# A change to a kernel

A Trainium2 kernel in raw Bass. Each change is traced through the code before it is run; then its result is given, and at the end why.

## The inputs

From the reference program:

~~~python
D_MODEL = 2048
BATCH = 1
SEQ = 256
DEPTH = 2
N_A_LAYERS = DEPTH // 2
N_B_LAYERS = DEPTH - N_A_LAYERS
SSM_WIDTH = D_MODEL // 2
SSM_GROUP = 16
SSM_GROUPS = SSM_WIDTH // SSM_GROUP
SSM_STATE = 64
DT_MIN = 0.001
DT_MAX = 0.1
N_HEADS = 16
HEAD_DIM = 128
N_KV_HEADS = 4
HEADS_PER_KV = N_HEADS // N_KV_HEADS
ATTN_WIDTH = N_HEADS * HEAD_DIM
KV_WIDTH = N_KV_HEADS * HEAD_DIM
N_BRANCH = 3
CMP_BLOCK = 32
CMP_STRIDE = 16
SEL_BLOCK = 64
N_SELECT = 16
WINDOW = 512
Q_BLOCK = 64
B_IN_WIDTH = ATTN_WIDTH * (1 + N_BRANCH) + N_BRANCH * N_HEADS
LN_EPS = 1e-5
DEEPNORM_ALPHA = (2 * DEPTH) ** 0.25
DEEPNORM_BETA = (8 * DEPTH) ** -0.25
MASK_VALUE = -1e30
FORCE_SCORE = 1e6
DEPTH_2 = 1
DIFF_WIDTH = D_MODEL // 2
SB_WIDTH = D_MODEL - DIFF_WIDTH
DIFF_QK_DIM = 64
DIFF_V_DIM = 2 * DIFF_QK_DIM
DIFF_HEADS = DIFF_WIDTH // DIFF_V_DIM
SB_HEAD_DIM = 128
SB_HEADS = SB_WIDTH // SB_HEAD_DIM
D_FF = 4 * D_MODEL
ROPE_THETA = 500000.0
ROPE_FRACTION_DEN = 4
BLOCK_Q = 128
def setup_inputs(seed=0):
    out = dict(first_inputs(seed))
    for name, value in second_inputs(seed + 1).items():
        if name != "x":
            out[name + "_2"] = value
    return out
def setup_inputs(seed=0):
    import zlib
    import numpy as np
    out = dict(_drawn_inputs(seed))
    spreads = {}
    factors = {'a_lam_re': 64.0,
     'a_b_re': 3.596,
     'a_b_im': 3.661,
     'a_c_re': 3.674,
     'a_c_im': 3.496,
     'a_b_glu': 38.178,
     'cmp_pos_k': 61.542,
     'cmp_pos_v': 8.0,
     'lambda_q1_2': 8.0,
     'lambda_k1_2': 8.0}
    for name, (base, spread) in spreads.items():
        noise = np.random.default_rng([zlib.crc32(name.encode()), seed]).standard_normal(out[name].shape)
        drawn = base * np.exp(spread * noise) if base else spread * noise
        out[name] = jnp.asarray(drawn.astype(out[name].dtype))
    for name, factor in factors.items():
        out[name] = (out[name] * factor).astype(out[name].dtype)
    return out
~~~

## The kernel

This version passes the check below. Parts that the changes do not touch are left out, as marked.

~~~python
import math
import numpy as np
import concourse.bass as bass
from concourse import mybir
F32 = mybir.dt.float32
F32R = mybir.dt.float32r
ALU = mybir.AluOpType
ACT = mybir.ActivationFunctionType
AX_X = mybir.AxisListType.X
P = 128
TOK = 256
NT = TOK // P
DM = 2048
KT = DM // P
COLS = 512
# ... lines 16 to 33 left out
PI_B = float(np.float32(TWO_PI - PI_A - (TWO_PI - PI_A) % (2.0 ** -20)))
PI_C = float(np.float32(TWO_PI - PI_A - PI_B))
NEG = -1e30
# ... lines 37 to 43 left out
G_BOUT, G_QKV, G_WOUT, G_MLP = 32, 36, 48, 52
N_UNITS = 82
LAST_ROOT, LAST_TILE = 6, 3
OUT_ORDER = ([(c, k) for c in range(2) for k in range(6)] + [(c, k) for c in range(2) for k in (6, 7)]
             + [(c, k) for c in (2, 3) for k in range(SLOTS)])
OUT_DONE = [14, 16, 24, 32]
GLU_ORDER = [(0, 0), (0, 1), (0, 2), (1, 0), (1, 1), (0, 3), (1, 2), (1, 3)]
NATURAL = [0, 1, 2, 3, 4, None, None, None, 5, 6, 7] + [None] * 5
SQUARED = [None, 0, 1, 2, 3, None, None, None, 4, 5, 6, 7] + [None] * 4
TURN_ORDER = [(0, 0), (0, 1), (1, 0), (1, 1), (0, 2), (1, 2), (0, 3), (1, 3)]
class Steps:
    def __init__(self, eng, sem):
        self.eng, self.sem, self.base, self.n = eng, sem, 0, 0
    def inc(self, ins):
        ins.then_inc(self.sem, 1)
        self.n += 1
        return self.base + self.n
    def wait(self, value=None):
        self.eng.wait_ge(self.sem, self.base + self.n if value is None else value)
    def link(self, ins):
        self.inc(ins)
# ... lines 65 to 71 stand in the diff
CONST_W = _at
CONST_FIRST = P + 16
def constants():
    c = np.zeros((P, CONST_W), np.float32)
    def put(name, value):
        at, width = _CONST[name]
# ... lines 78 to 84 stand in the diff
    rot = np.zeros((P, P), np.float32)
    inv_freq = (np.float32(500000.0) ** (-np.arange(0, 16, 2, dtype=np.float32) / np.float32(16))).astype(np.float32)
    cos, sin = np.ones((P, TOK), np.float32), np.zeros((P, TOK), np.float32)
    pos = np.arange(TOK, dtype=np.float32)
    for d in range(P):
        if d % 64 < 8:
            rot[d + 8, d] = -1.0
        elif d % 64 < 16:
            rot[d - 8, d] = 1.0
        if d % 64 < 16:
            angle = pos * inv_freq[d % 8]
            cos[d], sin[d] = np.cos(angle), np.sin(angle)
    put("rotate", rot)
    put("cos", cos)
    put("sin", sin)
    t = np.arange(NT)[None, :, None] * P + np.arange(P)[:, None, None]
    n = np.arange(16)[None, None, :]
    valid = (n * CSTRIDE + CBLOCK - 1 <= t) & (n < NCMP)
    put("cmp_valid", valid.astype(np.float32))
    put("cmp_bias", np.where(valid, 0.0, NEG).astype(np.float32))
    put("steps", np.broadcast_to(PH * np.concatenate([np.arange(8), 8 * np.arange(8)]).astype(np.float32), (P, 16)))
    return c
def build(nc, ins, out):
    from contextlib import ExitStack
    ctx = ExitStack()
    base = 16640
    top = [base]
    def at(name, shape, dt, offset):
        return nc.alloc_sbuf_tensor_at(name, shape, dt, offset=offset)
    def sem(name):
        return ctx.enter_context(nc.semaphore(name))
    K1 = 1024
    RAW = at("raw", [P, SLOTS, 2, COLS], F32, base)
    WH = at("w_high", [P, SPLIT, 2, COLS], F32R, base + 32 * K1)
    WL = at("w_low", [P, SPLIT, 2, COLS], F32R, base + 48 * K1)
    XX = at("x_high_low", [P, KT, 2, TOK], F32R, base + 64 * K1)
    XH, XL = (XX[:, :, part, :] for part in range(2))
    X = at("x_rows", [P, NT, DM], F32, base + 96 * K1)
    HH = at("h_high", [P, KT, TOK], F32R, base + 112 * K1)
    HL = at("h_low", [P, KT, TOK], F32R, base + 128 * K1)
    placed = {}
    def region(start, limit):
        place = [start]
        def take(name, shape, dt=F32):
            size = int(np.prod(shape[1:])) * 4
            t = at(name, shape, dt, base + place[0])
            placed[name] = base + place[0]
            place[0] += (size + 31) // 32 * 32
            assert place[0] <= limit, (name, place[0], limit)
            return t
        return take
    END = 207 * K1 + 500
    small = region(144 * K1, 157 * K1)
# ... lines 138 to 154 stand in the diff
    MS = small("mean_squares", [P, 8])
    HNC = small("head_gains", [P, 2])
    ssm = region(157 * K1, END)
    UT = ssm("u_cols", [P, CB, PH, NB])
    YT = ssm("y_cols", [P, CB, TOK])
    ZT = ssm("z_cols", [P, CB, TOK])
    BN = ssm("b_natural", [P, 2, NST, 16])
    RO = ssm("rotations", [P, 2, QST, NB])
    H = ssm("states", [P, 2, QST, NB])
    DECAY = ssm("decay", [P, 2, QST, NB])
    KD = ssm("tap_blocks", [P, 2, 3, P])
    DG = ssm("skip_diagonals", [P, 2, P])
    SP = ssm("ssm_params", [P, 16, NST])
    AK = ssm("a_powers", [P, 4, 2, NST])
    COEF = ssm("b_factors", [P, 4, 2, NST])
    PW = ssm("power_tmp", [P, 2, 3, 2, NST])
    CN = at("c_natural", [P, 2, CB, 64], F32, placed["y_cols"])
    UP = [at(f"u_phases{i}", [P, QST, NB], F32, placed["y_cols"] + (4 + 2 * i) * K1) for i in range(2)]
    BBC = at("b_powers_compact", [P, 2, QST, PH, 16], F32, placed["z_cols"] + 4 * K1)
    CXC = at("c_powers_compact", [P, 3, 2, QST, 16], F32, placed["z_cols"])
    BASE = at("rotation_base", [P, 2, NST, 16], F32, placed["transposed_tmp"])
    XF = [at("x_cols0", [P, KT // 2, TOK], F32, placed["u_cols"]), at("x_cols1", [P, KT // 2, TOK], F32, base + 112 * K1)]
    CX = [at(f"c_powers{i}", [P, PH, 2, QST, 2, 16], F32, base + (96 + 8 * i) * K1) for i in range(2)]
    GL = at("g_low", [P, CB, TOK], F32R, base + 96 * K1)
    core = region(112 * K1, 144 * K1)
# ... lines 180 to 185 left out
    kv = region(157 * K1, END)
# ... lines 187 to 192 left out
    kv_end = (157 + 16) * K1 + 256 + 2048
    comp = region(kv_end, END)
    KVC = comp("kv_cmp", [P, 2, TOK, 2, KVH + 1], F32R)
    GB = comp("gain_bias_half", [P, 2, DM // 2])
    HS = comp("cmp_sums", [P, 2, NCMP, KVH + 1])
    HC = comp("cmp_hidden", [P, 2, 16, KVH])
    W2 = comp("cmp_w2", [P, 2, HD])
    nsa = region(kv_end, END)
    OB = nsa("branch_out", [P, 3, NT, COLS])
    ZB = nsa("z_tmp", [P, NT, COLS])
    QT = nsa("q_cols", [P, 4, TOK])
    PB_ = nsa("probs", [P, 2, 384])
    PTB = nsa("probs_cols", [P, 2, 384])
    CP = nsa("cmp_probs", [P, 2, 4, 16])
    GATE = nsa("gates", [P, NT, GATES])
    NM = nsa("neg_max", [P, 2, 8])
    RS = nsa("row_sum", [P, 2, 8])
    OS = nsa("out_scale", [P, 2, 8])
    YB = OB[:, 0, :, :]
    PTC = nsa("cmp_probs_cols", [P, 2, COLS])
    GT = at("gate_cols", [P, TOK], F32, placed["probs"])
    GW = at("gate_w", [P, KT, GATES], F32, base + kv_end)
    GWS = [at("gate_w_high", [P, KT, GATES], F32R, base + kv_end + 3 * K1),
# ... lines 216 to 225 stand in the diff
    SV = att("sb_v_rows", [P, NT, COLS])
# ... lines 227 to 240 stand in the diff
    mlp = region(157 * K1, END)
    SUM = mlp("hidden_sums", [P, 2, COLS])
    HID = mlp("hidden_tmp", [P, 2, COLS])
    GF = mlp("last_gain", [P, DM])
    ACC = [ctx.enter_context(nc.psum_tensor(f"acc{i}", [P, NT, COLS], F32)) for i in range(2)]
    BANKS = [ctx.enter_context(nc.psum_tensor(f"banks{i}", [P, 2, COLS], F32)) for i in range(2)]
    BK = [BANKS[i // 2][:, i % 2, :] for i in range(4)]
    PAIRS = ACC + BANKS
    raw_in = [sem(f"raw_in{i}") for i in range(SLOTS)]
    hi_ready = sem("hi_ready")
    lo_ready = sem("lo_ready")
    slot_used = sem("slot_used")
    acc_free = sem("acc_free")
    act_part = sem("act_part")
    h_ready = sem("h_ready")
    tr_full = sem("tr_full")
    tr_tmp = sem("tr_tmp")
    split_done = sem("split_done")
    x_loaded = sem("x_loaded")
    const_in, params_in, ssm_in = sem("const_in"), sem("params_in"), sem("ssm_in")
    const_rest, xh_ready = sem("const_rest"), sem("xh_ready")
# ... lines 262 to 271 left out
    zeroed = sem("zeroed")
# ... lines 273 to 294 left out
    ms_rows, rstd_rows = sem("ms_rows"), sem("rstd_rows")
# ... lines 296 to 308 left out
    C_FILL, Q_FILL = 0, 2
# ... lines 310 to 321 left out
    def _(sp):
        def slot(unit, s, src, view=None):
# ... lines 324 to 327 left out
            dst = RAW[:, s, :, :] if view is None else view
            sp.dma_start(dst, src).then_inc(raw_in[s], 16)
# ... lines 330 to 337 left out
        def x_piece(i):
            cols = slice(i * COLS, (i + 1) * COLS)
# ... lines 340 to 375 left out
        for n in range(12):
            half, kind = divmod(n, 6)
            unit_wide(U_QKV + n, QKV_W, 1024 * kind + COLS * half)
# ... lines 379 to 391 left out
    def _(pe):
        def tick(tau, s, mode, pair, kt, start, stop, xh, xl):
            k = s % SPLIT
            pe.wait_ge(lo_ready, tau + 1)
            for j in range(2):
                first, last = start and j == 0, stop and j == 1
                for n, (xa, wa) in enumerate(((xh, WH), (xh, WL), (xl, WH))):
# ... lines 399 to 402 left out
                    else:
                        for m in range(4):
                            ins_ = nc.tensor.matmul(ACC[pair][:, m // 2, (m % 2) * TOK:(m % 2 + 1) * TOK],
                                                    wa[:, k, j, m * P:(m + 1) * P], xa[:, kt + j, :],
                                                    start=first and n == 0 and m % 2 == 0, stop=last and n == 2,
                                                    skip_group_check=True)
            ins_.then_inc(slot_used, 1)
        def gemm(unit, group, mode, xh=XH, xl=XL, ready=None, extras=None, s0=0, s1=SLOTS, kt0=0, parity=None):
# ... lines 411 to 462 left out
        def whole_tick(s):
            pe.wait_ge(raw_in[s], 16)
            pe.wait_ge(tr_tmp, TR_X + s + 1)
            for j in range(2):
                kt = 2 * s + j
                for m in range(4):
                    ins_ = nc.tensor.matmul(ACC[0][:, m // 2, (m % 2) * TOK:(m % 2 + 1) * TOK], RAW[:, s, j, m * P:(m + 1) * P],
                                            XF[kt // 8][:, kt % 8, :], start=kt == 0 and m % 2 == 0, stop=kt == KT - 1,
                                            skip_group_check=True)
# ... lines 472 to 484 left out
        def c_turn(n):
            bank = ring(C_FILL + n)
# ... lines 487 to 490 left out
            for ri in range(2):
                for cb in range(4):
                    for w in range(2):
                        pick = ID.rearrange("p (s w c) -> p s w c", w=2, c=16)[:, :, w, :]
                        o = bank[64 * w:64 * w + 64, (4 * ri + cb) * 64:(4 * ri + cb + 1) * 64].rearrange("p (s c) -> p s c", c=16)
                        ins_ = nc.tensor.matmul(o, CN[:, ri, 4 * n + cb, :], pick, start=True, stop=True)
            ins_.then_inc(ring_full, 1)
        def b_turn(q):
            pe.wait_ge(bb_spread, q + 1)
            for n in range(4):
                bank = ring(b_fill(q, n))
                for j in range(4):
                    rows = BB[:, j % 2, 2 * n + j // 2, :, :, :].rearrange("p k w c -> p (k w c)")
                    ins_ = nc.tensor.transpose(bank[:, j * P:(j + 1) * P], rows, ID)
                ins_.then_inc(ring_full, 1)
        def u_turn(q):
            bank = ring(u_fill(q))
            if q % 2 == 0:
                pe.wait_ge(acc_free, q // 2 + 1)
            for st in range(QST):
                s4 = st % 4
                for k in range(PH):
                    ins_ = nc.tensor.matmul(bank[32 * k:32 * k + 32, st * NB:(st + 1) * NB], ID[:, 32 * s4:32 * s4 + 32],
                                            UT[:, 2 * q + st // 4, PH - 1 - k, :], start=True, stop=True)
            ins_.then_inc(ring_full, 1)
        def bu(q):
            pe.wait_ge(ring_read, u_fill(q) + 1)
            for ri in range(2):
                bank = ring(bu_fill(q, ri))
                for st in range(QST):
                    ins_ = nc.tensor.matmul(bank[:, st * NB:(st + 1) * NB], BT[:, st, ri, :], UP[q % 2][:, st, :],
                                            start=True, stop=True)
                ins_.then_inc(ring_full, 1)
        def taps(q):
            pe.wait_ge(cx_first, q + 1)
            pe.wait_ge(cx_spread, q + 1)
            bank = ring(tap_fill(q))
            for cb in range(2):
                for s4 in range(4):
                    st = 4 * cb + s4
                    for ri in range(2):
                        cols = BB[:, ri, st, 0, :, :].rearrange("p w c -> p (w c)")
                        o = bank[32 * s4:32 * s4 + 32, 96 * cb:96 * cb + 96].rearrange("p (d c) -> p d c", d=3)
# ... lines 534 to 540 left out
            for cb in range(2):
                nc.tensor.matmul(y_[:, cb, :], DG[:, cb, :], UT[:, 2 * q + cb, :, :].rearrange("p i n -> p (i n)"),
                                 start=cb == 0, stop=False, skip_group_check=True)
            pe.wait_ge(ring_read, tap_fill(q) + 1)
            for cb in range(2):
                for d in range(3):
                    ins_ = nc.tensor.matmul(y_[:, cb, d * NB:3 * NB], KD[:, cb, d, :],
                                            UT[:, 2 * q + cb, 0:3 - d, :].rearrange("p i n -> p (i n)"),
                                            start=False, stop=False, skip_group_check=True)
            ins_.then_inc(taps_done, 1)
        def y(q):
            pe.wait_ge(hs_ready, q + 1)
            y_ = BK[3].rearrange("p (b t) -> p b t", b=2)
            for cb in range(2):
                for i in range(PH):
                    for ri in range(2):
                        for s4 in range(4):
                            st = 4 * cb + s4
                            late = i < PH - 1
                            ins_ = nc.tensor.matmul(y_[32 * s4:32 * s4 + 32, cb, i * NB + late:(i + 1) * NB],
                                                    CX[q % 2][:, i + 1 if late else 0, ri, st, :, :].rearrange("p w c -> p (w c)"),
                                                    H[:, ri, st, 0:NB - late], start=False, stop=ri == 1, skip_group_check=True)
# ... lines 563 to 676 left out
        def rows_turn(g):
            pe.wait_ge(rows_ready, g + 1)
            for i in range(2):
                for j in range(2):
                    for t in range(NT):
                        h = 2 * i + j
                        ins_ = nc.tensor.transpose(BK[i][:, (j * NT + t) * P:(j * NT + t + 1) * P],
                                                   YB[:, t, h * P:(h + 1) * P], ID)
                ins_.then_inc(tr_full, 1)
        def group(g, more):
            def scores(n):
                if n == 0:
                    pe.wait_ge(acc_free, g * 4 + (G_NSA + 1))
                if n < 2:
                    pe.wait_ge(tr_tmp, g * 2 + (TR_Y - 1 + n))
                if n >= 2:
                    pe.wait_ge(p_ready, g * 10 + (n - 1))
                bank = BK[n % 2]
                if n < 2:
                    for h in range(4):
                        ins_ = nc.tensor.matmul(bank[:, h * 16:(h + 1) * 16], QT[:, h, n * P:(n + 1) * P],
# ... lines 698 to 709 stand in the diff
                if n:
                    pe.wait_ge(pt_ready, g * 10 + n)
                if n < 2:
                    for h in range(4):
                        ins_ = nc.tensor.transpose(BK[2][0:16, h * P:(h + 1) * P], CP[:, n, h, :], ID)
                else:
                    for b in range(3):
                        ins_ = nc.tensor.transpose(BK[2][:, b * P:(b + 1) * P], PB_[:, n % 2, b * P:(b + 1) * P], ID)
                ins_.then_inc(t_full, 1)
            def values(n):
                pe.wait_ge(pt_ready, g * 10 + (n + 1))
                if n:
                    pe.wait_ge(o_read, g * 10 + n)
                if n < 2:
                    for h in range(4):
                        ins_ = nc.tensor.matmul(BK[3][:, h * P:(h + 1) * P], PTC[:, n % 2, h * P:(h + 1) * P],
                                                VC[:, g:g + 1, :].rearrange("p o d -> p (o d)"), start=True, stop=True)
                else:
                    v = VS if n < 6 else VW
                    for b, (t, k) in enumerate(((0, 0), (1, 0), (1, 1))):
                        ins_ = nc.tensor.matmul(BK[3][:, t * P:(t + 1) * P], PTB[:, n % 2, b * P:(b + 1) * P],
# ... lines 731 to 743 left out
                gemm(g * 4 + (U_NSA + 4), g * 4 + (G_NSA + 4), "cols", parity=0)
            if more:
                rows_turn(g)
        for g in range(4):
            group(g, g < 3)
        for u in range(3):
            gemm(U_BOUT + u, G_BOUT + u, "rows", HH, HL,
                 ready=(lambda s: pe.wait_ge(split_done, TR_Y + s + 1)) if u == 0 else None,
                 extras=(lambda s: rows_turn(3) if s == 2 else None) if u == 0 else None)
        pe.wait_ge(acc_free, G_BOUT + 2)
        for s in range(SPLIT):
            tick((U_BOUT + 3) * SLOTS + s, s, "rows", (G_BOUT + 3) % 2, 2 * s, s == 0, False, HH, HL)
        tiles_apart(U_BOUT + 3, (G_BOUT + 3) % 2, 2 * SPLIT, False, HH, HL)
        for b in range(4):
            tile_turn(TR_H, 0, b, 8)
        for b in range(2):
            tile_turn(TR_H, 1, b, 8)
        def root_columns():
            pe.wait_ge(root_diag, 1)
            for t_ in range(NT):
                ins_ = nc.tensor.matmul(BK[3][:, t_ * P:(t_ + 1) * P], const("ones"), RD[:, t_, :], start=True, stop=True)
# ... lines 765 to 771 stand in the diff
                                        dst[:, 2 * b:2 * b + 2, :].rearrange("p m t -> p (m t)"), start=True, stop=True)
                ins_.then_inc(rot_full, 1)
        def diff_scores(n):
# ... lines 775 to 791 stand in the diff
            if n % 4 == 0:
                pe.wait_ge(tr_tmp, TR_MIX + 8 * (n // 4))
            else:
                pe.wait_ge(b_act, n)
            for b in range(3):
                ins_ = nc.tensor.transpose(BK[2][:, b * P:(b + 1) * P], P1[:, n % 2, b * P:(b + 1) * P], ID)
            ins_.then_inc(b_full, 1)
        def weigh(order, cols, ready, v, h):
            pe.wait_ge(*ready)
            if order:
                pe.wait_ge(on_dve, order)
            if 1 <= order % 8 <= 4:
                pe.wait_ge(tr_tmp, TR_MIX + order)
            for b, (t, k) in enumerate(((0, 0), (1, 0), (1, 1))):
                ins_ = nc.tensor.matmul(BK[3][:, t * P:(t + 1) * P], cols[:, b * P:(b + 1) * P],
                                        v[:, k, h * HD:(h + 1) * HD], start=b < 2, stop=b != 1)
            ins_.then_inc(c_full, 1)
        def head_turn(order, turned):
            pe.wait_ge(on_dve, order + 1)
            bank = BK[3] if order % 8 < 4 else BK[2]
            if order % 8 >= 4:
                pe.wait_ge(b_act, turned)
                pe.wait_ge(tr_tmp, TR_MIX + order)
            for t in range(NT):
                ins_ = nc.tensor.transpose(bank[:, t * P:(t + 1) * P], ON[:, order % 2, t, :], ID)
# ... lines 817 to 826 left out
        def sb_sums(n):
# ... lines 828 to 830 left out
            c = SC[:, n % 2, :]
            nc.tensor.matmul(BK[1][:, 0:384], const("later"), c, start=True, stop=False, skip_group_check=True)
            nc.tensor.matmul(BK[1][:, P:TOK], const("ones"), c[:, TOK:384], start=False, stop=True,
                             skip_group_check=True).then_inc(sb_summed, 1)
        def second_stage(kind, j, i):
            for h in range(4):
# ... lines 837 to 847 left out
                else:
# ... lines 849 to 852 left out
                    if i == 4 * h + 6:
                        weigh(order, SA[:, n % 2, :], (f_pool, n + 1), SV, h)
                    if i == 4 * h + (11 if j else 9):
                        head_turn(order, 4 * j + 4)
        for n in range(12):
            j, kind = divmod(n, 6)
            def beside(s, n=n, j=j, kind=kind):
                if n == 0 and s in (1, 3):
                    tile_turn(TR_H, 1, 2 + s // 2, 8)
                if s == 1 and kind in (1, 2):
                    rotate(2 * j + kind - 1)
# ... lines 864 to 895 left out
        def wide(unit, free, pairs, ready=None, extras=None):
            for s in range(SLOTS):
# ... lines 898 to 901 left out
                for m in range(4):
# ... lines 903 to 905 left out
                    for j in range(2):
                        nc.tensor.matmul(both, WH[:, k, j, m * P:(m + 1) * P], XX[:, 2 * s + j, :, :].rearrange("p c t -> p (c t)"),
                                         start=s == 0 and j == 0, stop=False, skip_group_check=True)
                    for j in range(2):
                        ins_ = nc.tensor.matmul(both[:, 0:TOK], WL[:, k, j, m * P:(m + 1) * P], XH[:, 2 * s + j, :],
                                                start=False, stop=s == SLOTS - 1 and j == 1, skip_group_check=True)
# ... lines 912 to 933 left out
    def _(act):
        seen = [SLOTS]
# ... lines 936 to 954 left out
        def squares(c):
            cols = slice(c * COLS, (c + 1) * COLS)
# ... lines 957 to 959 left out
        rows = [(PR[0:32, 1, :], ins["a_lam_re"][0].rearrange("(s w) p -> s (w p)", w=2)),
                (PR[32:64, 1, :], ins["a_lam_im"][0].rearrange("(s w) p -> s (w p)", w=2)),
                (LDT[64:96, :], ins["a_log_dt"][0].rearrange("(s w) -> s w", w=2)),
                (PR[96:128, 1, :], ins["cmp_pos_v"])]
        for dst, src in rows:
            act.dma_start(dst, src).then_inc(ssm_in, 16)
# ... lines 966 to 984 left out
        def c_copy(n):
            bank = filled(C_FILL + n)
            for ri in range(2):
                ins_ = nc.scalar.activation(CC[:, ri, 16 * n:16 * n + 16, :].rearrange("p s c -> p (s c)"),
                                            bank[:, 256 * ri:256 * ri + 256], ACT.Copy, scale=-1.0 if ri else 1.0)
            ins_.then_inc(ring_read, 1)
        def c_spread(q):
            act.wait_ge(ring_read, C_FILL + q // 2 + 1)
            if q < 2:
                act.wait_ge(zeroed, 5)
            else:
                act.wait_ge(y_full, q - 1)
            for w in range(2):
                h = slice(64 * w, 64 * w + 64)
                ins_ = nc.scalar.activation(CX[q % 2][h, 0, :, :, w, :], CC[h, :, 8 * q:8 * q + 8, :], ACT.Copy)
            ins_.then_inc(cx_first, 1)
        def b_spread(q):
# ... lines 1002 to 1004 left out
            else:
                act.wait_ge(zeroed, 1)
            for w in range(2):
                h = slice(64 * w, 64 * w + 64)
# ... lines 1009 to 1011 left out
        def c_powers_spread(q):
            act.wait_ge(cx_ready, q + 1)
            for w in range(2):
                h = slice(64 * w, 64 * w + 64)
# ... lines 1016 to 1018 left out
        def b_copy(q):
            for n in range(4):
                bank = filled(b_fill(q, n))
                if q and n == 0:
                    act.wait_ge(ring_full, bu_fill(q - 1, 1) + 1)
                nc.scalar.activation(BT[:, 2 * n:2 * n + 2, :, :].rearrange("p s r n -> p (s r n)"), bank[:, :], ACT.Copy).then_inc(ring_read, 1)
        def u_turned(q):
            bank = filled(u_fill(q))
            nc.scalar.activation(UP[q % 2][:, :, :].rearrange("p s n -> p (s n)"), bank[:, :], ACT.Copy).then_inc(ring_read, 1)
        def bu_copy(q):
            if q:
                act.wait_ge(inputs_read, q)
            for ri in range(2):
                bank = filled(bu_fill(q, ri))
                nc.scalar.activation(BU[:, ri, :, :].rearrange("p s n -> p (s n)"), bank[:, :], ACT.Copy).then_inc(ring_read, 1)
        def taps_copy(q):
            bank = filled(tap_fill(q))
            if q:
                act.wait_ge(taps_done, q)
            else:
                act.wait_ge(zeroed, 2)
            for s4 in range(4):
                h = slice(32 * s4, 32 * s4 + 32)
                dst = KD.rearrange("p b d c -> p (b d) c")[h, :, 32 * s4:32 * s4 + 32]
                ins_ = nc.scalar.activation(dst, bank[h, 0:192].rearrange("p (a c) -> p a c", c=32), ACT.Copy)
# ... lines 1044 to 1072 left out
        def beside(tau):
# ... lines 1074 to 1094 left out
            if tau == 6:
                act.wait_ge(params_done, 2)
                diagonals(0)
                act.wait_ge(zeroed, 3)
# ... lines 1099 to 1188 left out
        def tile_turned(first, m, row, gain, bias):
# ... lines 1190 to 1193 left out
            for j in range(4):
                kt = 4 * b + j
                ins_ = nc.scalar.activation(TMP[:, m % 2, :, :].rearrange("p j t -> p (j t)")[:, j * P:(j + 1) * P],
                                            BK[b][:, j * P:(j + 1) * P], ACT.Identity,
                                            scale=PT[:, row, gain + kt:gain + kt + 1], bias=PT[:, row, bias + kt:bias + kt + 1])
# ... lines 1199 to 1203 left out
        def half_copy(unit_, group, dst, scale=1.0):
            done(SLOTS * (unit_ + 1))
            nc.scalar.activation(dst, ACC[group % 2][:, 0, :], ACT.Copy, scale=scale).then_inc(act_part, 1)
# ... lines 1207 to 1233 left out
        def group(g, more, base_):
            def probs(n):
# ... lines 1236 to 1241 left out
                for t in range(NT):
                    lo, w = (0, P) if t == 0 else (P, TOK)
                    ins_ = nc.scalar.activation(PB_[:, n % 2, lo:lo + w], BK[n % 2][:, lo:lo + w], ACT.Exp,
# ... lines 1245 to 1274 left out
        def q_epilogue(g):
            act.wait_ge(slot_used, g * 32 + SLOTS * (U_NSA + 5))
            nc.scalar.activation(flat(QT[:, 0:2, :]), ACC[0][:, 0, :], ACT.Copy, scale=HD ** -0.5).then_inc(act_part, 1)
        done(SLOTS * (U_NSA + 1))
        nc.scalar.activation(flat(QT[:, 0:2, :]), ACC[0][:, 0, :], ACT.Copy, scale=HD ** -0.5).then_inc(act_part, 1)
        first_tick = SLOTS * (U_NSA + 1)
        assert seen[0] == first_tick + LEAD, (seen[0], first_tick)
        with act.Fori(0, 3) as g:
            seen[0] = LEAD
            group(g, True, g * 32 + first_tick)
        seen[0] = first_tick + 96 + LEAD
        group(3, False, 0)
        for u in range(4):
            unit(extras=(lambda s: rows_copy(3) if s == 2 else None) if u == 0 else None)
        act.wait_ge(ln_cols, 1)
        for m in range(8):
            tile_turned(TR_H, m, 1, 0, 16)
            if m in (3, 5, 6):
                high(0)
        def row_square(i):
            t, c = divmod(i, 4)
            act.wait_ge(x_rows, i + 1)
            if i:
                act.wait_ge(row_squares, i)
            nc.scalar.activation(SQR[:, :], X[:, t, c * COLS:(c + 1) * COLS], ACT.Square, accum_out=CS[:, t, c:c + 1]).then_inc(row_squares, 1)
        def lambda_powers():
            act.wait_ge(lam_dve, 1)
# ... lines 1302 to 1308 stand in the diff
            for b in range(2):
                nc.scalar.activation(flat(dst[:, 2 * b:2 * b + 2, :]), ACC[n % 2][:, b, :], ACT.Copy,
                                     scale=64 ** -0.5 if n % 2 == 0 else 1.0).then_inc(rot_raw, 1)
        def qkv_epilogue(n):
            j, kind = divmod(n, 6)
            if kind < 2:
                raw_epilogue(2 * j + kind)
                return
            if kind in (3, 4):
                return
            dst = {2: DV[:, 0, :], 5: SV[:, 0, :]}[kind]
            if j and kind == 2:
                act.wait_ge(c_full, 4)
            if j == 0 and kind == 2:
                act.wait_ge(rstd_rows, 5)
            half_copy(U_QKV + n, G_QKV + n, dst, RSTD[:, 0:1])
        def norm_squares(order):
            act.wait_ge(c_full, order + 1)
            for t in range(NT):
                ins_ = nc.scalar.activation(JUNK[:, t, :], BK[3][:, t * P:(t + 1) * P], ACT.Square,
                                            accum_out=SM[:, order % 2, 8 + t:9 + t])
            ins_.then_inc(ss_act, 1)
# ... lines 1331 to 1335 left out
        def second_stage(kind, j, i):
            for h in range(4):
                n = 4 * j + h
                order = 8 * j + (0 if kind == "diff" else 4) + h
                if kind == "diff":
                    if i == 4 * h:
                        for m in range(2):
                            dst = (P1, P2)[m]
# ... lines 1344 to 1346 left out
                            for t in range(NT):
                                lo, w = (0, P) if t == 0 else (P, TOK)
                                ins_ = nc.scalar.activation(dst[:, n % 2, lo:lo + w], BK[m][:, lo:lo + w], ACT.Exp,
# ... lines 1350 to 1361 left out
                else:
                    if i == 4 * h:
                        act.wait_ge(sb_abs, n + 1)
                        a = SA[:, n % 2, :]
# ... lines 1366 to 1368 left out
                    if i == 4 * h + 4:
                        act.wait_ge(f_dve, 2 * n + 2)
                        nc.scalar.activation(SA[:, n % 2, :], SB[:, n % 2, :], ACT.Exp).then_inc(sb_act, 1)
# ... lines 1372 to 1439 left out
        seen[0] = base_ + 192 + LEAD
# ... lines 1441 to 1452 left out
    def _(v):
        steps = Steps(v, dve_steps)
        seen = [SLOTS]
        V = nc.vector
# ... lines 1457 to 1494 left out
        V.tensor_copy(PR[64:96, 1, :].rearrange("s (w p) -> s w p", w=2), LDT[64:96, :].unsqueeze(2).to_broadcast([32, 2, 64])).then_inc(rows_set, 1)
# ... lines 1496 to 1560 left out
        def b_powers(q, ri):
            st = slice(8 * q, 8 * q + 8)
# ... lines 1563 to 1579 left out
        def c_powers(q, ri):
            st = slice(8 * q, 8 * q + 8)
# ... lines 1582 to 1597 left out
        def rotations(q, i):
            wide = [P, QST, 8, 8]
            st = slice(8 * q, 8 * q + 8)
# ... lines 1601 to 1608 left out
        both = [P, 2, QST * NB]
# ... lines 1610 to 1670 left out
        def beside(tau):
# ... lines 1672 to 1723 left out
            if tau == 12:
# ... lines 1725 to 1727 left out
                steps.inc(V.tensor_copy(CAUSAL_R[:, :], const("causal")))
                steps.inc(V.tensor_copy(ID_R[:, :], const("ident")))
# ... lines 1730 to 1830 left out
        def half_copy(unit_, group, dst, scale=1.0):
            part()
            v.wait_ge(slot_used, SLOTS * (unit_ + 1))
            ins_ = V.tensor_scalar(dst, ACC[group % 2][:, 1, :], scale, None, ALU.mult, ALU.bypass)
# ... lines 1835 to 1846 left out
        def positions():
            kvc_low(1)
            v.wait_ge(acc_free, G_KV + 2)
            for i, src in enumerate((PT[:, 0, 80:112], PT[:, 1, 96:128])):
                for part_ in range(2):
                    steps.inc(V.tensor_scalar(KVC[:, i, :, part_, KVH].rearrange("p (b t) -> p b t", b=2),
                                              const("ones").unsqueeze(1).to_broadcast([P, 2, P]), 0.0, None, ALU.mult, ALU.bypass))
# ... lines 1854 to 1892 left out
        def rows_split(g):
            for i in range(2):
                v.wait_ge(tr_tmp, g * 2 + (TR_Y + i + 1))
                kt = slice(g * 4 + 2 * i, g * 4 + 2 * i + 2) if isinstance(g, int) else bass.ds(g * 4 + 2 * i, 2)
                split(HH[:, kt, :], HL[:, kt, :], TMP[:, i, :, :])
        def group(g, more, base_):
            def maxima(n):
# ... lines 1900 to 1907 left out
                for t in range(NT):
                    lo, w = (0, P) if t == 0 else (P, TOK)
                    ins_ = V.tensor_reduce(NM[:, n % 2, t:t + 1], BK[n % 2][:, lo:lo + w], AX_X, ALU.max, negate=True)
# ... lines 1911 to 1974 left out
        def q_epilogue(g, share):
            v.wait_ge(act_part, share)
            v.wait_ge(slot_used, g * 32 + SLOTS * (U_NSA + 5))
            V.tensor_scalar(flat(QT[:, 2:4, :]), ACC[0][:, 1, :], HD ** -0.5, None, ALU.mult, ALU.bypass).then_inc(acc_free, 1)
# ... lines 1979 to 1983 left out
        with v.Fori(0, 3) as g:
            seen[0], steps.base, steps.n = LEAD, g * per + n0, 0
            group(g, True, g * 32 + first_tick)
            assert steps.n == per, steps.n
        seen[0], steps.base, steps.n = first_tick + 96 + LEAD, 0, n0 + 3 * per
# ... lines 1989 to 1999 left out
        def natural(i):
            t, c = divmod(i, 4)
            cols = slice(c * COLS, (c + 1) * COLS)
# ... lines 2003 to 2015 left out
            for t in range(NT):
                ins_ = V.tensor_scalar(RD[:, t, :], ID, RSTD[:, t:t + 1], None, ALU.mult, ALU.bypass)
                if t:
                    ins_.then_inc(root_diag, 1)
                else:
                    steps.inc(ins_)
        def rotary_tables():
            v.wait_ge(root_cols, 1)
            steps.link(V.tensor_copy(RR[:, :], BK[3][:, 0:TOK]))
            for name in ("cos", "sin"):
                steps.inc(V.tensor_tensor(const(name), const(name), RR[:, :], ALU.mult))
            steps.wait()
        def lambda_sums():
            v.wait_ge(lam_in, 64)
            steps.link(V.tensor_tensor(LAM4[:, 0:4:2, :], LAM4[:, 0:4:2, :], LAM4[:, 1:4:2, :], ALU.mult))
            V.tensor_reduce(LSM[:, 0:2], LAM4[:, 0:4:2, :], AX_X, ALU.add).then_inc(lam_dve, 1)
        def lambdas():
            v.wait_ge(lam_act, 1)
            steps.link(V.tensor_tensor(LSM[:, 2:3], LSM[:, 1:2], LSM[:, 0:1], ALU.subtract))
            steps.inc(V.tensor_scalar(LSM[:, 3:4], LSM[:, 2:3], -LAM_INIT, None, ALU.add, ALU.bypass))
            v.wait_ge(hn_in, 32)
# ... lines 2037 to 2043 stand in the diff
                wide = [P, 2, TOK]
                ins_ = V.tensor_tensor(RT[:, :, :], ACC[group % 2][:, b, :].rearrange("p (m t) -> p m t", m=2),
# ... lines 2046 to 2052 stand in the diff
                    steps.link(ins_)
        def qkv_epilogue(n):
            j, kind = divmod(n, 6)
            if kind < 2:
                return
            if kind in (2, 5):
                half_copy(U_QKV + n, G_QKV + n, (DV if kind == 2 else SV)[:, 1, :], RSTD[:, 1:2])
                return
            v.wait_ge(slot_used, SLOTS * (U_QKV + n + 1))
            if j and kind == 3:
                v.wait_ge(c_full, 8)
            for b in range(2):
                dst = (SQ if kind == 3 else SK)[:, 2 * b:2 * b + 2, :]
                ins_ = V.scalar_tensor_tensor(dst, ACC[(G_QKV + n) % 2][:, b, :].rearrange("p (m t) -> p m t", m=2),
                                              HD ** -0.5 if kind == 3 else 1.0, RR[:, :].unsqueeze(1).to_broadcast([P, 2, TOK]),
                                              ALU.mult, ALU.mult)
                if b:
                    ins_.then_inc(acc_free, 1)
                else:
                    steps.inc(ins_)
        def mean_square(order):
# ... lines 2074 to 2088 left out
        def diagonal(x):
            return x.rearrange("p (b q) -> p b q", b=3)[:, 0:3:2, :]
        def second_stage(kind, j, i):
            for h in range(4):
# ... lines 2093 to 2095 left out
                if kind == "diff":
                    if i == 4 * h:
                        for m in range(2):
                            v.wait_ge(a_full, 2 * n + m + 1)
                            for t in range(NT):
                                lo, w = (0, P) if t == 0 else (P, TOK)
                                ins_ = V.tensor_reduce(SM[:, r, 2 * m + t:2 * m + t + 1], BK[m][:, lo:lo + w], AX_X, ALU.max, negate=True)
# ... lines 2103 to 2109 left out
                        for t in range(NT):
                            lo, w = (0, P) if t == 0 else (P, TOK)
                            p1, p2 = P1[:, r, lo:lo + w], P2[:, r, lo:lo + w]
# ... lines 2113 to 2124 left out
                else:
                    if i == 4 * h:
                        v.wait_ge(sb_full, n + 1)
                        s_ = BK[0][:, 0:384]
                        a, b, c = SA[:, r, :], SB[:, r, :], SC[:, r, :]
# ... lines 2130 to 2134 left out
                        V.tensor_tensor(diagonal(c), diagonal(c), const("strict").unsqueeze(1).to_broadcast([P, 2, P]),
                                        ALU.mult).then_inc(f_dve, 1)
                    if i == 4 * h + 4:
                        v.wait_ge(sb_summed, n + 1)
                        b = SB[:, r, :]
# ... lines 2140 to 2242 left out
        with v.Fori(1, 3) as q:
            seen[0], steps.base, steps.n = LEAD, q * per + n0, 0
            quarter(q, q * 64 + base_, False)
            assert steps.n == per, steps.n
        seen[0], steps.base, steps.n = base_ + 192 + LEAD, 0, n0 + 3 * per
        quarter(3, 0, True)
        def last_gains(c):
            cols = slice(c * COLS, (c + 1) * COLS)
# ... lines 2251 to 2276 left out
    def _(pool):
        GP = nc.gpsimd
        steps = Steps(pool, pool_steps)
        GP.memset(PR[:, 0, :], 0.0).then_inc(pool_steps, 1)
# ... lines 2281 to 2287 left out
        for dst, src in rows:
            pool.dma_start(dst, src).then_inc(params_in, 16)
        for i, name in enumerate(("diff_head_norm_2", "sb_head_norm_2")):
            pool.dma_start(HNC[:, i:i + 1], ins[name][0].rearrange("(p o) -> p o", o=1)).then_inc(hn_in, 16)
        GP.memset(BB[:, :, :, :, :, :], 0.0).then_inc(zeroed, 1)
        GP.memset(KD[:, :, :, :], 0.0).then_inc(zeroed, 1)
        GP.memset(DECAY[:, :, :, 0:1], 0.0).then_inc(zeroed, 1)
        pool.wait_ge(tr_full, TR_X + 8)
        for i in range(2):
            GP.memset(CX[i][:, :, :, :, :, :], 0.0).then_inc(zeroed, 1)
        def rsqrt(n, t0=0, t1=NT):
            pool.wait_ge(ms_rows, n)
            GP.tensor_tensor(RSTD[:, t0:t1], MS[:, t0:t1], MHALF[:, t0:t1], ALU.pow).then_inc(rstd_rows, 1)
        def gains(dst, name, layer, cols):
            src = ins[name][layer] if layer is not None else ins[name]
            return dst, src[cols].partition_broadcast(P)
# ... lines 2304 to 2307 left out
        for half in range(2):
            cols = slice(half * DM // 2, (half + 1) * DM // 2)
            if half:
# ... lines 2311 to 2313 left out
            if half == 0:
                rsqrt(1, 0, 1)
                rsqrt(2, 1, 2)
                pool.wait_ge(tr_full, TR_X1 + 8)
            pool.wait_ge(gain_in, 32 * (half + 1))
            if half == 0:
                steps.n = 1
            for n in range(4):
                t, part_ = n % 2, slice(n // 2 * COLS, (n // 2 + 1) * COLS)
                xr = X[:, t, half * DM // 2 + n // 2 * COLS:half * DM // 2 + (n // 2 + 1) * COLS]
                pool.wait_ge(slot_used, U_KV * SLOTS + 3 + 16 * half + 4 * n)
                steps.link(GP.tensor_tensor(xr, xr, GB[:, 0, part_], ALU.mult))
                pool.wait_ge(slot_used, U_KV * SLOTS + 5 + 16 * half + 4 * n)
                ins_ = GP.tensor_tensor(xr, xr, GB[:, 1, part_], ALU.add)
                if half and n == 3:
                    ins_.then_inc(natural_done, 1)
                else:
                    steps.inc(ins_)
        for i, name in enumerate(("ln_g", "ln_b")):
            pool.dma_start(PR[16 * i:16 * i + 16, 1, :], tiles(ins[name][1])).then_inc(ln_cols_in, 16)
        pool.wait_ge(comp_dve, 4)
        pool.dma_start(GW[:, :, :], B_IN[:, ZW * 4:ZW * 4 + GATES].rearrange("(k p) n -> p k n", p=P)).then_inc(gw_in, 16)
        pool.wait_ge(tr_full, TR_Y + 8)
# ... lines 2337 to 2342 stand in the diff
        rsqrt(4, 1, 2)
        rsqrt(5)
        def head_rsqrt(order):
            pool.wait_ge(ms_dve, order + 1)
            r = order % 2
            GP.tensor_tensor(SM[:, r, 20:22], SM[:, r, 18:20], MHALF[:, 0:2], ALU.pow).then_inc(r_pool, 1)
        def second_stage(kind, j, i):
            for h in range(4):
                n = 4 * j + h
                order = 8 * j + (0 if kind == "diff" else 4) + h
                if kind == "diff":
                    if i == 4 * h + 3:
                        head_rsqrt(order)
                else:
                    if i == 4 * h + 5:
                        pool.wait_ge(sb_act, 3 * n + 3)
                        d = SA[:, n % 2, :].rearrange("p (b q) -> p b q", b=3)[:, 0:3:2, :]
                        GP.tensor_tensor(d, d, const("strict").unsqueeze(1).to_broadcast([P, 2, P]), ALU.mult).then_inc(f_pool, 1)
                    if i == 4 * h + 7:
                        head_rsqrt(order)
        for j in range(2):
            for kind in ("diff", "sb"):
# ... lines 2365 to 2375 left out
def kernel(**inputs):
# ... lines 2377 to 2382 left out
    for name in NAMES + ["consts"]:
        a = constants() if name == "consts" else _np.ascontiguousarray(inputs[name])
# ... lines 2385 to 2390 left out
~~~

## The check

Each version is built for the chip and then run in the instruction-level simulator with its race detector on. The run must end, and the outputs must be finite and agree with the reference within bounds. A version can fail by a data race, a semaphore race, a deadlock, NaN or inf, wrong values, a read of memory that it has not written, or a refusal by the build. The simulator fills memory that was never written with NaN and refuses most reads of bytes that still belong to an earlier tile.

## Change 1, to the kernel above

~~~diff
--- before.py
+++ after.py
@@ -65,7 +65,7 @@
         self.wait()
 _CONST = {}
 _at = 0
-for _name, _width in [("ident", P), ("steps", 16), ("causal", P), ("rotate", P), ("strict", P), ("later", P), ("ones", P),
+for _name, _width in [("ident", P), ("steps", 16), ("causal", 3 * P), ("rotate", P), ("strict", P), ("later", P), ("ones", P),
                       ("cos", TOK), ("sin", TOK), ("cmp_bias", NT * 16), ("cmp_valid", NT * 16)]:
     _CONST[_name] = (_at, _width)
     _at += _width
@@ -78,7 +78,8 @@
         c[:, at:at + width] = value.reshape(P, width)
     row, col = np.arange(P)[:, None], np.arange(P)[None, :]
     put("ident", (row == col).astype(np.float32))
-    put("causal", np.where(col <= row, 0.0, NEG).astype(np.float32))
+    diagonal = np.where(col <= row, 0.0, NEG).astype(np.float32)
+    put("causal", np.concatenate([diagonal, np.zeros((P, P), np.float32), diagonal], axis=1))
     put("strict", (row < col).astype(np.float32))
     put("later", (row > col).astype(np.float32))
     put("ones", np.ones((P, P), np.float32))
@@ -138,17 +139,17 @@
     CST = small("constants", [P, CONST_W])
     PR = small("param_rows", [P, 2, P])
     PT = small("param_cols", [P, 2, P])
-    LDT = small("log_dt_rows", [P, 2])
     TMP = small("transposed_tmp", [P, 2, 2, TOK])
     def const(name):
         a, w = _CONST[name]
         return CST[:, a:a + w]
     ID = const("ident")
-    CAUSAL_R = small("causal_rounded", [P, P], F32R)
+    CAUSAL_R = at("causal_rounded", [P, 3 * P], F32R, placed["constants"] + 4 * _CONST["causal"][0])
     ID_R = small("ident_rounded", [P, P], F32R)
     STATS = at("ln_stats", [P, NT, 4, 6], F32, placed["param_rows"])
     CS = at("chunk_squares", [P, NT, 4], F32, placed["param_rows"] + 256)
     MV = small("mean_var", [P, NT, 2])
+    LDT = at("log_dt_rows", [P, 2], F32, placed["mean_var"])
     RSTD = small("rstd", [P, 8])
     MHALF = small("minus_half", [P, 8])
     TINY = small("tiny", [P, 2])
@@ -216,10 +217,10 @@
            at("gate_w_low", [P, KT, GATES], F32R, base + kv_end + 6 * K1)]
     HN = at("normed_rows", [P, NT, DM], F32, base + 173 * K1)
     GB2 = at("gain_bias", [P, 2, DM], F32, base + 181 * K1)
-    SQR = at("row_squares_out", [P, COLS], F32, base + 199 * K1)
+    SQR = at("row_squares_out", [P, COLS], F32, base + 203 * K1)
     att = region(157 * K1, END)
     DQ = att("diff_q_cols", [P, 4, TOK])
-    DK = att("diff_k_cols", [P, 4, TOK])
+    DK = att("diff_k_halves", [P, 2, 4, TOK])
     DV = att("diff_v_rows", [P, NT, COLS])
     SQ = att("sb_q_cols", [P, 4, TOK])
     SK = att("sb_k_cols", [P, 4, TOK])
@@ -227,14 +228,13 @@
     P1 = att("probs_first", [P, 2, 384])
     P2 = att("probs_second", [P, 2, 384])
     PT2 = att("mixed_cols", [P, 2, 384])
-    SA = att("stick_a", [P, 2, 384])
-    SB = att("stick_b", [P, 2, 384])
-    SC = att("stick_c", [P, 2, 384])
+    SA, SB, SC = (at(f"stick_{x}", [P, 2, 384], F32, placed[y]) for x, y in zip("abc", ("probs_first", "probs_second", "mixed_cols")))
     RT = att("rotary_tmp", [P, 2, TOK])
     ON = att("head_rows", [P, 2, NT, HD])
     JUNK = att("squares", [P, NT, HD])
     SM = att("head_small", [P, 2, 24])
     RR = att("root_columns", [P, TOK])
+    KR = att("diff_k_cols", [P, 4, TOK])
     RD = at("root_diagonals", [P, NT, P], F32, placed["rotary_tmp"])
     LAM4 = at("lambda_rows", [P, 4, 64], F32, base + 206 * K1)
     LSM = at("lambda_small", [P, 8], F32, base + 207 * K1)
@@ -698,12 +698,12 @@
                                                 KC[:, :, g:g + 1].rearrange("p n o -> p (n o)"), start=True, stop=True)
                 else:
                     h, keys = (n - 2) % 4, KS if n < 6 else KW
+                    nc.tensor.matmul(bank[:, 0:3 * P], ID_R[:, :], CAUSAL_R[:, :], start=True, stop=False, skip_group_check=True)
                     for t in range(NT):
                         lo, w = (0, P) if t == 0 else (P, TOK)
-                        nc.tensor.matmul(bank[:, lo:lo + w], QT[:, h, t * P:(t + 1) * P],
-                                         keys[:, g:g + 1, 0:w].rearrange("p o k -> p (o k)"), start=True, stop=False)
-                        d = lo + w - P
-                        ins_ = nc.tensor.matmul(bank[:, d:d + P], ID_R[:, :], CAUSAL_R[:, :], start=False, stop=True)
+                        ins_ = nc.tensor.matmul(bank[:, lo:lo + w], QT[:, h, t * P:(t + 1) * P],
+                                                keys[:, g:g + 1, 0:w].rearrange("p o k -> p (o k)"),
+                                                start=False, stop=t == NT - 1, skip_group_check=True)
                 ins_.then_inc(s_full, 1)
             def turn(n):
                 pe.wait_ge(p_ready, g * 10 + (n + 1))
@@ -765,7 +765,7 @@
             ins_.then_inc(root_cols, 1)
         def rotate(n):
             pair = [G_QKV, G_QKV + 1, G_QKV + 6, G_QKV + 7][n] % 2
-            dst = (DQ, DK)[n % 2]
+            dst = (DQ, KR)[n % 2]
             for b in range(2):
                 pe.wait_ge(rot_raw, 2 * n + b + 1)
                 ins_ = nc.tensor.matmul(ACC[pair][:, b, :], const("rotate"),
@@ -775,17 +775,17 @@
             h = n % 4
             if h == 0:
                 pe.wait_ge(acc_free, G_QKV + 6 * (n // 4) + 3)
+                pe.wait_ge(zeroed, 7)
             if n:
                 pe.wait_ge(a_act, 2 * n)
             if n == 4:
                 pe.wait_ge(f_dve, 8)
             for m in range(2):
+                nc.tensor.matmul(BK[m][:, 0:3 * P], ID_R[:, :], CAUSAL_R[:, :], start=True, stop=False, skip_group_check=True)
                 for t in range(NT):
                     lo, w = (0, P) if t == 0 else (P, TOK)
-                    nc.tensor.matmul(BK[m][:, lo:lo + w], DQ[64 * m:64 * m + 64, h, t * P:(t + 1) * P],
-                                     DK[64 * m:64 * m + 64, h, 0:w], start=True, stop=False)
-                    d = lo + w - P
-                    ins_ = nc.tensor.matmul(BK[m][:, d:d + P], ID_R[:, :], CAUSAL_R[:, :], start=False, stop=True)
+                    ins_ = nc.tensor.matmul(BK[m][:, lo:lo + w], DQ[:, h, t * P:(t + 1) * P], DK[:, m, h, 0:w],
+                                            start=False, stop=t == NT - 1, skip_group_check=True)
                 ins_.then_inc(a_full, 1)
         def diff_turn(n):
             pe.wait_ge(w_dve, n + 1)
@@ -1302,7 +1302,7 @@
             nc.scalar.activation(LSM[:, 0:2], LSM[:, 0:2], ACT.Exp).then_inc(lam_act, 1)
         def raw_epilogue(n):
             unit_ = U_QKV + [0, 1, 6, 7][n]
-            dst = (DQ, DK)[n % 2]
+            dst = (DQ, KR)[n % 2]
             done(SLOTS * (unit_ + 1))
             if n >= 2:
                 act.wait_ge(a_full, 8)
@@ -2037,7 +2037,7 @@
             steps.link(V.tensor_scalar(HNC[:, 0:1], HNC[:, 0:1], 1.0 - LAM_INIT, None, ALU.mult, ALU.bypass))
         def rotary(n):
             group = [G_QKV, G_QKV + 1, G_QKV + 6, G_QKV + 7][n]
-            dst = (DQ, DK)[n % 2]
+            dst = (DQ, KR)[n % 2]
             for b in range(2):
                 v.wait_ge(rot_full, 2 * n + b + 1)
                 d = dst[:, 2 * b:2 * b + 2, :]
@@ -2046,7 +2046,14 @@
                                        const("sin").unsqueeze(1).to_broadcast(wide), ALU.mult)
                 steps.inc(ins_)
                 steps.link(V.tensor_tensor(d, d, const("cos").unsqueeze(1).to_broadcast(wide), ALU.mult))
-                ins_ = V.tensor_tensor(d, d, RT[:, :, :], ALU.add)
+                if n % 2:
+                    for m in range(2):
+                        half = slice(64 * m, 64 * m + 64)
+                        ins_ = V.tensor_tensor(DK[half, m, 2 * b:2 * b + 2, :], d[half, :, :], RT[half, :, :], ALU.add)
+                        if m == 0:
+                            steps.inc(ins_)
+                else:
+                    ins_ = V.tensor_tensor(d, d, RT[:, :, :], ALU.add)
                 if b:
                     ins_.then_inc(acc_free, 1)
                 else:
@@ -2337,6 +2344,9 @@
         pool.wait_ge(o_read, 40)
         for i, name in enumerate(("ln_g", "ln_b")):
             pool.dma_start(GB2[:, i, :], ins[name][1].partition_broadcast(P)).then_inc(gain_in, 16)
+        for m in range(2):
+            GP.memset(DK[64 - 64 * m:128 - 64 * m, m, :, :], 0.0).then_inc(zeroed, 1)
+            pool.wait_ge(zeroed, 6 + m)
         for i, name in enumerate(("lambda_q1_2", "lambda_k1_2", "lambda_q2_2", "lambda_k2_2")):
             pool.dma_start(LAM4[:, i, :], ins[name][0].partition_broadcast(P)).then_inc(lam_in, 16)
         rsqrt(3, 0, 1)
~~~

### Trace

1. The hunks in order.
   - `_CONST`: "causal" grows from 128 to 384 columns, so `CONST_W` grows by 256.
   - `constants()`: "causal" becomes diagonal, zeros, diagonal.
   - `small`: `LDT` moves onto `mean_var`, and `CAUSAL_R` [P, 384] moves onto the bytes of `const("causal")`.
   - `SQR` moves from 199 K to 203 K. `DK` becomes [P, 2, 4, TOK].
   - `SA/SB/SC` alias `P1/P2/PT2`. A new `KR` [P, 4, TOK] follows `RR`.
   - NSA `scores`: one mask matmul opens the bank and scores accumulate onto it.
   - `rotate`, `raw_epilogue`, `rotary`: k goes to `KR`. `rotary` writes its final sum into halves of `DK`.
   - `diff_scores`: mask first, full 128-row contraction, and a wait `zeroed` 7.
   - Pool: two memsets of `DK` halves, with `zeroed` going to 6 and 7.

2. Space in `small`, limit 157 K - 144 K = 13312 bytes. The constants are 128+16+384+4·128+256+256+32+32 = 1616 floats, or 6464 bytes. Adding `PR` 1024, `PT` 1024, `TMP` 4096 and `ID_R` 512 gives 13120. Six 32-byte slots (`MV`, `RSTD`, `MHALF`, `TINY`, `MS`, `HNC`) bring it to 13312. The assert is `<= limit`, so it holds with nothing to spare.

3. Space in `att`, in K from base:
   - DQ 157, DK 161-169, DV 169, SQ 173, SK 177, SV 181-185
   - P1 185, P2 188, PT2 191-194
   - RT 194-196, ON 196-198, JUNK 198-199
   - SM 199, RR 199K+192, KR 200K+192 to 204K+192.

   `LAM4` starts at 206 K. It fits.

4. Is the in-place rounding sound? `V.tensor_copy(CAUSAL_R[:, :], const("causal"))` now has 384 columns on both sides at the same address. An exact overlap leaves each read port ahead of its own write, unlike the shifted overlap the Trainium skill (VectorE perf modes) warns of. The F32R name is written before PE reads it. The wait before the copy is in unprinted lines, but it already had to cover the DMA of that constant. `put` reshapes [128, 384] to width 384. `CONST_FIRST` still covers ident and steps only.

5. `LDT` is 8 bytes inside the 16 of `MV`. The DMA fills it for partitions 64:96, and DVE reads it in the early `PR[64:96, 1, :]` copy. `MV` belongs to the later row statistics. Its writing line is left out, so nothing printed puts that write before the copy.

6. PSUM groups. The mask matmul with `start=True` writes columns 0:384 and sets their bits. Then t=0 adds at 0:128 and t=1 at 128:384, both `start=False`. The Trainium skill (PSUM) says a matmul without first_mm adds where the bit is set. No second start clears the bank. Mask blocks: t=0 wants the diagonal at 0:128. t=1 wants zeros at 128:256 and the diagonal at 256:384. The constant supplies exactly that. The t=0 matmul never carries stop, but last_mm has no effect on data, and `skip_group_check=True` is on every member. Widths are 384, 128 and 256, all within one bank.

7. Do halves of `DK` hold the right thing? The m=0 memset covers partitions 64:128 of `DK[:, 0]`, and m=1 covers 0:64 of `DK[:, 1]`. `rotary` writes 0:64 of m=0 and 64:128 of m=1. The sets are complementary. With all 128 rows of `DQ`, the contraction leaves only half m, since the other half is finite times zero. For n=1 and n=3 the written slices are 0:2 and 2:4, all four heads. The zero halves are never rewritten by `rotary`, so j=1 keeps them.

8. What do the memsets overwrite? 161-169 K lies in `kv` (157 K to 175.25 K). Pool has passed `tr_full TR_Y + 8` and `pool.wait_ge(o_read, 40)`. Four groups give ten output reads each, so every `scores` and `values` matmul has completed before that value. `HN` starts at 173 K, `GB2` at 181 K and nsa buffers at 175.25 K, so none touches `DK` afterwards. The reader is covered by `pe.wait_ge(zeroed, 7)`.

9. `zeroed` counts: BB 1, KD 2, DECAY 3, two CX 4 and 5, then 6 and 7. Pool waits 6 before issuing the second memset and 7 after it, all from one engine. Older waits are at 1, 2, 3 and 5. No ambiguity. No cycle either: the pool's preceding waits concern the finished NSA stage.

10. DVE `rotary`, n odd. Inputs `d[half]`, `RT[half]` and the output start in the same quadrant (0 or 64). For b=0, m=0 increments steps and m=1 goes through `steps.link`. For b=1, m=0 increments steps and m=1 carries `acc_free`. Could PE read the m=0 bytes early? DVE is a strict FIFO, and the skill says the next op, if held, does not start until the pipe drains. The DRAIN is no data fence for a same-engine read. The reader here is PE after a completion increment of the later instruction, ordered behind m=0. The extra increments sit outside the `Fori` bodies whose counts are asserted and are counted by `steps.n`.

11. Reuse of `KR` and `DK` for j=1. ACT writes `KR` at n=3 after `act.wait_ge(a_full, 8)`. a_full needs PE past acc_free G_QKV+3, hence past `rotary(1)`'s reads of `KR`. DVE overwrites `DK` after `rot_full`, which follows ACT's `rot_raw`, itself behind a_full 8. Both are closed.

12. `SQR` at 203-205 K overlaps the tail of `KR` (to 204K+192) and old `PTC`. `PTC`'s last PE read is in NSA group 3, and `row_square` waits on `x_rows` after the out projection. For `KR`: ACT writes it in `raw_epilogue(1)` after unit n=1's last tick. `rotary(0)` needs `RR`, from `root_columns`, behind `root_diag`, and rstd is behind all row squares. Pair reuse at n=2 forces `root_columns` no later than unit 1. Its exact call is left out. `SQR` contents are never read, so a late value would do no harm.

13. `RD`/`RT` at 194 K lie over `GB2` (181-197 K). `RD` is written after RSTD, hence after every row square, after every `x_rows`, after the gains were used. `SQ`, `SK` and `SV` now cover `HN`/`GB2`. They are written at kinds 3, 4 and 5, after that. `DV` moves to 169-173 K, still `kv` bytes, and ACT waits `rstd_rows` 5.

14. Riskiest: `SA/SB/SC` over `P1/P2/PT2`. SB n=0 writes slot 0, whose last diff user is n=2. SB n=1 writes slot 1, last used by diff n=3. DVE begins only after `sb_full n + 1` from PE. PE's reads in `diff_turn` and `weigh` precede that if the sb scores follow the diff stage. The calling lines (864-895) are left out. Dependencies suggest diff beside units 3-5, since DV is unit 2. SV is unit 5 and `weigh` comes at i=6, so sb falls beside units 6-8. The second diff needs unit 8 done, so units 9-11.

15. The reverse direction. `diff_scores(4)` waits `f_dve` 8. That alone would not cover SA's last reads by `weigh(n=3)` at i=18. ACT writes P1 only after a_full 9 from PE. In PE order `weigh` i=18 and `head_turn` i=21 fit a 24-tick window before it. P1 slot 0's last sb user is n=2, read at i=14. ACT's read of SB and pool's write of SA reach PE through `f_pool`. That closes given the windows.

16. `GF` (165-173 K) now covers DK's tail and DV instead of DV and SQ. Their last readers are the j=1 diff stage, earlier than SQ's last reader, so its existing guard is no weaker.

17. Weighing: no certain fault was found. `small` fits to the byte, mask and halves are algebraically right, and new waits match counts. The riskiest access is sb writing `P1`'s bytes, ordered by `v.wait_ge(sb_full, n + 1)` behind PE's diff reads. The residual risk is a race there or at SQR/KR. The forecast is a pass.

Verdict before the run: it passes the check (chance of passing: 83 in 100).

### Result

The version passed the check. It also gave the right result on a Trainium2 chip.

## Why change 1 passed

A near version failed with a data race:

~~~text
RaceCondition: Serialization hazard (Pool instruction with Q7 core 0 writing SBUF partitions 64-79 then Pool instruction with Q7 core 4 writing SBUF partitions 64-79): the earlier instruction is Pool instruction #50 and engine Pool is only synchronized with Pool instructions through #44 when the current instruction issues; two Q7 cores both reading, or both writing, the same 16 SBUF partitions at the same time can corrupt data and hang the Pool engine (seen on trn2 hardware). Make the Pool engine wait for the earlier instruction's completion before it issues the current one.
Earlier instruction:
[cut]
~~~

From that version to this one:

~~~diff
--- before.py
+++ after.py
@@ -2347,4 +2347,5 @@
         for m in range(2):
             GP.memset(DK[64 - 64 * m:128 - 64 * m, m, :, :], 0.0).then_inc(zeroed, 1)
+            pool.wait_ge(zeroed, 6 + m)
         for i, name in enumerate(("lambda_q1_2", "lambda_k1_2", "lambda_q2_2", "lambda_k2_2")):
             pool.dma_start(LAM4[:, i, :], ins[name][0].partition_broadcast(P)).then_inc(lam_in, 16)
~~~

The fragile place is the first new memset, `DK[64 - 64 * m:128 - 64 * m, m, :, :]` with m=0. It starts at partition 64, so Q7 core 0 writes 64-79. A later Pool instruction over all partitions gives 64-79 to core 4. The message cuts off its instruction details, but core 0 on 64-79 fits a start at 64, and m=0 is the only printed Pool compute write with that start. The later one is likely `rsqrt(3, 0, 1)`, a `GP.tensor_tensor` on `RSTD[:, t0:t1]`. Its `pool.wait_ge(ms_rows, n)` does not wait for the memset.

The near version had no wait after the memsets, and the message says Pool was "only synchronized with Pool instructions through #44". Here `pool.wait_ge(zeroed, 6 + m)` makes Pool wait for 6 after m=0. The m=1 memset starts at 0 and uses cores 0-3 on 0-63, the map of a full operand, so the wait for 6 is enough for this pair. Keeping only that wait was not run.

The GPSIMD page adds that consecutive Pool instructions are no barrier between cores. Before the change the printed Pool compute operands all start at 0, so each core kept its own partitions.

The trace in hindsight. The forecast was right. Step 9 came nearest, noting that Pool waits for 6 and 7, but it tested those waits only for count ambiguity and cycles, never for which core writes which partitions. Step 17 then ranked "sb writing `P1`'s bytes" as riskiest and left the memset's hazard unmentioned. One reason in step 12 is false: a late `SQR` write would land on the tail of `KR`, which is read, so that `SQR` itself is never read does not make it harmless; only the order of the ACT writes does. Steps 4 and 5 rested in part on left-out lines, as did 12, and the stage windows in 14 and 15 were inferred without lines 864-895. The pass settles, for the checker, the doubts over the 13312-byte fit, the rounding in place, the shared stick and probability buffers, and `SQR` over `KR`.

To carry over. When a change adds a Pool compute instruction whose operand starts above partition 0, map its Q7 cores from that start and check that a completion wait or an explicit drain separates it from other Pool instructions in which another core works on the same 16 partitions, both cores reading or both writing.
